# A change to a kernel

A Trainium2 kernel in raw Bass. Each change is traced through the code before it is run; then its result is given, and at the end why.

## The inputs

From the reference program:

~~~python
D_MODEL = 1024
BATCH = 1
SEQ = 512
DEPTH = 1
CHUNK = 64
A_HEADS = 8
A_HEAD_DIM = 64
A_WIDTH = A_HEADS * A_HEAD_DIM
A_LEFT_CHUNKS = 8
A_BAND = (A_LEFT_CHUNKS + 1) * CHUNK
REL_CLIP = 128
B_BLOCK = 128
B_GROUPS = 4
B_WIDTH = D_MODEL // 2
B_GROUP_DIM = B_WIDTH // B_GROUPS
C_WIDTH = D_MODEL // 2
C_BLOCKS = 8
C_BLOCK_DIM = C_WIDTH // C_BLOCKS
CONV_WIDTH = 4
LRU_C = 8.0
N_BRANCH = 3
IN_COLS = 3 * A_WIDTH + 2 * B_WIDTH + 2 * C_WIDTH + N_BRANCH * D_MODEL
N_GROUPS = 4
EXPERTS_PER_GROUP = 4
N_EXPERTS = N_GROUPS * EXPERTS_PER_GROUP
TOP_K = 2
D_EXPERT = D_MODEL // 2
EPS = 1e-6
kernel_name = 'hybrid_streaming_gated_trunk'
~~~

The reference program's inputs, by name, type and shape:

~~~text
x: float32 [1, 512, 1024]
norm1_g: float32 [1, 1024]
w_in: float32 [1, 1024, 6656]
b_gate: float32 [1, 3, 1024]
rel_bias: float32 [1, 8, 257]
sgu_norm_g: float32 [1, 512]
sgu_w: float32 [1, 4, 128, 128]
sgu_b: float32 [1, 4, 128]
conv_w: float32 [1, 4, 512]
conv_b: float32 [1, 512]
rg_wa: float32 [1, 8, 64, 64]
rg_ba: float32 [1, 512]
rg_wx: float32 [1, 8, 64, 64]
rg_bx: float32 [1, 512]
rg_lambda: float32 [1, 512]
w_branch: float32 [1, 3, 512, 1024]
w_out: float32 [1, 1024, 1024]
norm2_g: float32 [1, 1024]
router_grp_w: float32 [1, 1024, 4]
router_grp_b: float32 [1, 4]
router_exp_w: float32 [1, 1024, 16]
router_exp_b: float32 [1, 16]
exp_w_gate: float32 [1, 16, 1024, 512]
exp_w_up: float32 [1, 16, 1024, 512]
exp_w_down: float32 [1, 16, 512, 1024]
final_norm_g: float32 [1024]
~~~

## The kernel

This version passes the check below. Parts that the changes do not touch are left out, as marked.

~~~python
from collections import namedtuple
from contextlib import ExitStack
import concourse.bass as bass
from concourse import mybir
F32 = mybir.dt.float32
F32R = mybir.dt.float32r
BF16 = mybir.dt.bfloat16
I32 = mybir.dt.int32
ALU = mybir.AluOpType
ACT = mybir.ActivationFunctionType
AX = mybir.AxisListType
P = 128
TOK = 512
NT = TOK // P
D = 1024
KD = D // P
AW = 512
HEADS = 8
DH = AW // HEADS
CHUNK = 64
NPAIR = AW // P
CLIP = 128
LRU_C = 8.0
CONV = 4
NG = 4
EPG = 4
NE = NG * EPG
DE = D // 2
EPS = 1e-6
NEG = -1e30
Q0, K0, V0, U0, SV0, XG0, XR0, GL0 = (AW * i for i in range(8))
HI_SLOTS = 4
RAW_MIX = 4
AHEAD = 3
PER_PAIR = 5
PER_OUT = 9
B_SV = 0
B_V = 4
B_PAIR = 8
B_GATE = B_PAIR + PER_PAIR * NPAIR
B_OUT = B_GATE + PER_OUT * NPAIR
B_EXP = B_OUT + 8
PER_TILE = 12
PAIRED = 14
XR, KK, QQ, UU, XG = range(PER_PAIR)
BRANCH_ORDER = (2, 1, 0)
GROUPS = (((0, 3),), ((1, 3),), ((0, 1), (1, 1)), ((0, 2), (0, 0)), ((1, 2), (1, 0)))
TOGETHER = ((0, 1), (2,), (3, 4))
PER_ATT = len(GROUPS)
N_GROUPS = PER_ATT * NPAIR
LAST_STEP = N_GROUPS + 2
def parts(g):
    at, out = 0, []
    for h, i in GROUPS[g % PER_ATT]:
        out.append((h, i, at, P * (i + 1)))
        at += P * (i + 1)
    return out
PAR_LAM, PAR_CB, PAR_BA, PAR_BX, PAR_CW, PAR_GATE = (NPAIR * n for n in (0, 1, 2, 3, 4, 8))
N_PAR = PAR_GATE + 3 * KD
OVER = 7
MAX_TILES = NE + OVER
PER_EXPERT = TOK // P
SLOT_TILES = NE * PER_EXPERT + 1
ZERO_ROW = (SLOT_TILES - 1) * P
PLACED = (2, 3, 3)
BIG = 3.0e38
LO_DVE_0 = 32
LAST_BLOCKS = (((1, "g", 0, 0), (1, "g", 2, 0))
# ... lines 69 to 72 left out
def build(nc, a, out):
    slots = nc.dram_tensor("slots", [SLOT_TILES * P, D], F32, kind="Internal").ap()
    toep = nc.dram_tensor("toep", [HEADS, 3 * P], F32, kind="Internal").ap()
# ... lines 76 to 80 left out
    with ctx:
        def sem(name):
            return ctx.enter_context(nc.semaphore(name))
        def psum(name, shape, dt=F32):
            return ctx.enter_context(nc.psum_tensor(name, shape, dt))
        def sb(stack, name, shape, dt=F32):
            return stack.enter_context(nc.sbuf_tensor(name, shape, dt))
# ... lines 88 to 102 left out
        AREA_A, AREA_B = 30 * 256, 34 * 256
# ... lines 104 to 133 left out
        with ExitStack() as s2:
# ... lines 135 to 153 left out
            xT_lo = sb(s2, "xT_lo", [P, KD, P], F32R)
            hT_hi = sb(s2, "hT_hi", [P, DE // P, P], F32R)
            hT_lo = sb(s2, "hT_lo", [P, DE // P, P], F32R)
            silu = sb(s2, "silu", [P, DE])
# ... lines 158 to 162 left out
        def tile0_part(x, g):
            k = sum(PLACED[:g])
            return x[:, k:k + PLACED[g], :].rearrange("p k n -> p (k n)")
# ... lines 166 to 174 left out
        def score_home(g, h=0):
            return ps[:, (4, 5, 4 + h, 4, 5)[g % PER_ATT], :]
        def probsT_of(g):
            if g % 2 == 0:
                return probsT[:, :]
            return igate_decay[:, 0, :] if g // PER_ATT == NPAIR - 1 else macc[:, 1, :]
        def turned_x(t):
            return ps[:, 2 * t:2 * t + 2, :].rearrange("p a (b n) -> p (a b) n", n=P)
        def macc_of(k):
            return gate_buf[:, 3, :] if k % 2 == 0 else macc[:, 0, :]
        def probs_of(n):
            return probs_third[:, :] if n % 3 == 2 else probs[:, n % 3, :]
        one_hot = raw[:, 1, 0:NT * P]
        sel = first_lo[:, 0:NT, :]
        SUMS = ("acc0", "acc1", "acc2", "z0", "acc3", "z1", "second3", "z2", "z3")
        def summed(name):
            return SUMS.index(name) + 1
        def y_lo(t):
            return raw_mg[:, t, :]
        def y_hi(t):
            return raw_mg[:, 4 + t, :] if t < 3 else raw[:, 0, :]
        ps = psum("ps", [P, 8, 512])
        S = {n: sem(n) for n in (
# ... lines 198 to 208 left out
            "exp_in exp_done scattered tab "
            "x_even_in x_odd_in xT_ps xT_hi_done xT_done silu_done hid_done hT_ps hT_hi_done hT_done "
            "y_act y_even_stored y_odd_stored y_last_stored before_last_stored sel_ps sel_done z_ps "
            "y_sum y_sq y_stat y_rstd y_norm y_out dve_chain").split()}
        raw_in = [sem(f"raw_in{s}") for s in range(RAW_MIX)]
# ... lines 214 to 221 left out
        EVEN, ODD = (even_buf, even_in), (odd_buf, odd_in)
        def raw_buf(b):
            return raw[:, b % RAW_MIX, :] if b < B_EXP else even_buf[b - B_EXP]
        def landed(eng, b):
            if b < B_EXP:
                eng.wait_ge(raw_in[b % RAW_MIX], 16 * (b // RAW_MIX + 1))
            else:
                eng.wait_ge(even_in[b - B_EXP], 16)
        x_even, x_odd, y_even, y_odd = (xn2[:, n, :] for n in range(4))
        At = namedtuple("At", "i here here_count then then_count x x_in x_count y y_free y_count")
        def at_even(q):
            return At(2 * q, EVEN, 16 * q + 16, ODD, 16 * q + 16, x_odd, S["x_odd_in"], 16 * q + 16,
                      y_odd, S["y_odd_stored"], 16 * q)
        def at_odd(q):
            return At(2 * q + 1, ODD, 16 * q + 16, EVEN, 16 * q + 32, x_even, S["x_even_in"], 16 * q + 32,
                      y_even, S["y_even_stored"], 16 * q + 16)
        def at_last(n):
            count = 16 * (PAIRED // 2)
            return At(n + (PAIRED - 1), EVEN, n * 16 + count, EVEN, n * 16 + (count + 16),
                      x_even, S["x_even_in"], n * 16 + (count + 16), y_tile[:, :], S["y_last_stored"], n * 16)
        def loop_block(i, r):
            return i * PER_TILE + (B_EXP + 8 + r - PER_TILE)
        def place(at, r):
            (bufs, sems), count = (at.here, at.here_count) if r < PER_TILE else (at.then, at.then_count)
            return bufs[r % PER_TILE], sems[r % PER_TILE], count
        def lo_wait(eng, b):
            if b < B_EXP:
                eng.wait_ge(S["lo_pool"], b + 1)
            else:
                eng.wait_ge(S["lo_dve"], LO_DVE_0 + b - B_EXP + 1)
        def lo_wait_loop(eng, i, r):
            eng.wait_ge(S["lo_dve"], loop_block(i, r) - (B_EXP - 1 - LO_DVE_0))
        def split_hi(b):
            landed(nc.scalar, b)
            if b >= HI_SLOTS:
                nc.scalar.wait_ge(S["w_used"], b - HI_SLOTS + 1)
            nc.scalar.activation(w_hi[:, b % HI_SLOTS, :], raw_buf(b), ACT.Copy)\
                .then_inc(S["hi_act"], 1)
        def split_hi_loop(at, r):
            buf, landed_in, count = place(at, r)
            nc.scalar.wait_ge(landed_in, count)
            nc.scalar.wait_ge(S["w_used"], loop_block(at.i, r) - (HI_SLOTS - 1))
            nc.scalar.activation(w_hi[:, (8 + r) % HI_SLOTS, :], buf, ACT.Copy).then_inc(S["hi_act"], 1)
        def split_lo(eng, b):
            eng.wait_ge(S["hi_act"], b + 1)
            eng.tensor_tensor(w_lo[:, b % HI_SLOTS, :], raw_buf(b),
                              w_hi[:, b % HI_SLOTS, :].bitcast(F32), ALU.subtract)\
               .then_inc(S["lo_pool"] if b < B_EXP else S["lo_dve"], 1)
        def split_lo_loop(at, r):
            nc.vector.wait_ge(S["hi_act"], loop_block(at.i, r) + 1)
            nc.vector.tensor_tensor(w_lo[:, (8 + r) % HI_SLOTS, :], place(at, r)[0],
                              w_hi[:, (8 + r) % HI_SLOTS, :].bitcast(F32), ALU.subtract)\
               .then_inc(S["lo_dve"], 1)
        def pair_block(j, r):
            return B_PAIR + PER_PAIR * j + r
        def out_block(m, r):
            return B_GATE + PER_OUT * m + r
        def gate_steps(r):
            first = PER_ATT * (NPAIR - 1)
            return [first + r] if r < 6 else [first + 6, first + 7] if r == 6 else []
# ... lines 282 to 284 left out
            def rows2(w, k0, c0):
                return w[k0 * P:(k0 + 2) * P, c0:c0 + 512].rearrange("(k p) n -> p k n", p=P)
            def load(b, src, n_k):
                if b >= RAW_MIX:
                    lo_wait(sp, b - RAW_MIX)
                sp.dma_start(raw_buf(b).rearrange("p (k n) -> p k n", k=n_k), src).then_inc(raw_in[b % RAW_MIX], 16)
            def load_block(places, r, src):
                bufs, sems = places
                sp.dma_start(bufs[r].rearrange("p (k n) -> p k n", k=2), src).then_inc(sems[r], 16)
            def tile_source(e, before, r):
                if r < 4:
                    return rows2(w_g[e], 2 * r, 0)
                if r < 8:
                    return rows2(w_u[e], 2 * (r - 4), 0)
                return rows2(w_d[before], 2 * (r % 2), 512 * ((r - 8) // 2))
# ... lines 300 to 325 left out
            def cols(c0):
                return w_in[:, c0:c0 + P].rearrange("(k p) n -> p k n", p=P)
# ... lines 328 to 370 left out
            def load_rows(block, dst, landed_in, turned):
                sp.wait_ge(S["xT_ps"], turned)
                sp.dma_start(dst, slots[bass.ds(block * P, P), :]).then_inc(landed_in, 16)
            def rows_after(i, places):
                if places is EVEN:
                    load_rows((i + 1) * PER_EXPERT, x_odd, S["x_odd_in"], i)
                else:
                    load_rows((i + 1) * PER_EXPERT, x_even, S["x_even_in"], i)
# ... lines 379 to 484 left out
            def x2_power(t):
                pool.wait_ge(S["x2_stat"], t + 1)
                pool.tensor_tensor(stat[:, 5, t:t + 1], stat[:, 4, t:t + 1], minus_half[:, :], ALU.pow)\
                    .then_inc(S["x2_rstd"], 1)
# ... lines 489 to 502 left out
            def gather(k, dst, t):
                pool.indirect_dma_start(
                    dst, None, slots,
                    bass.IndirectOffsetOnAxis(ap=slot_idx[:, 2 * t + k:2 * t + k + 1], axis=0))\
                    .then_inc(got_in[k][t], 16)
# ... lines 508 to 519 left out
        def _(act):
            act.dma_start(g1_row[:, :], a["norm1_g"][0:1, :]).then_inc(S["g1_in"], 16)
            act.dma_start(probs[0:HEADS, 0, 0:2 * CLIP + 1], a["rel_bias"][0]).then_inc(S["relb_in"], 16)
            def x_square(t):
                act.wait_ge(x0_in[t], 16)
                if t > 0:
                    act.wait_ge(S["x0_sq_done"], t)
                act.activation(x0_sq[:, :], x0[:, t, :], ACT.Square, accum_out=stat[:, 0, t:t + 1])\
                   .then_inc(S["x0_sq_done"], 1)
            def x_hi(t):
                act.wait_ge(S["x0_turned"], t + 1)
                act.activation(xn_hi[:, :, t * P:(t + 1) * P], turned_x(t), ACT.Copy)\
                   .then_inc(S["xn_hi_done"], 1)
# ... lines 533 to 581 left out
            def attention(step):
                take_probsT(step - 3)
                exps(step - 1)
            def a_out_hi(jp):
                act.wait_ge(S["out_ps"], PER_ATT * (jp + 1))
                act.activation(br_hi[:, 0, jp, :], ps[:, 7, :], ACT.Copy).then_inc(S["a_hi"], 1)
            def take(b, dst, func):
                act.wait_ge(S["w_used"], b + 1)
                act.activation(dst, ps[:, b % 2, :], func).then_inc(S["taken"], 1)
            def c_hi(j):
                act.wait_ge(S["c_mid"], j + 1)
                act.activation(br_hi[:, 2, j, :], gx[:, :], ACT.Copy).then_inc(S["ch"], 1)
            def b_hi(j):
                act.wait_ge(S["b_mid"], j + 1)
                act.activation(br_hi[:, 1, j, :], gu[:, :], ACT.Copy).then_inc(S["bh"], 1)
# ... lines 597 to 660 left out
            def mg_hi_part(k):
                act.wait_ge(S["macc_done"], k + 1)
                act.activation(mg_hi[:, k, :], macc_of(k), ACT.Copy, scale=0.5).then_inc(S["mg_hi_done"], 1)
# ... lines 664 to 681 left out
                        for c in range(2):
                            mg_hi_part(2 * (m - 1) + c)
            for b in range(B_OUT + AHEAD, B_EXP):
                split_hi(b)
                if b == B_OUT + AHEAD:
                    for c in range(2):
                        mg_hi_part(KD - 2 + c)
            def x2_square(half, t):
                n = NT * half + t
                act.wait_ge(S["x2_done"], n + 1)
                if n > 0:
                    act.wait_ge(S["x2_sq"], n)
                act.activation(y_tile[:, 0:512], x_rows[:, t, 512 * half:512 * (half + 1)], ACT.Square,
                               accum_out=stat[:, 4 * half, t:t + 1]).then_inc(S["x2_sq"], 1)
            def take_turned(n):
                act.wait_ge(S["turned_ps"], n + 1)
                if n >= 4:
                    act.wait_ge(S["logits_ps"], n - 3)
                act.activation(quarters[:, n % 4, :], ps[:, 4, :], ACT.Copy).then_inc(S["turned_done"], 1)
            def x2_scale(t):
                act.wait_ge(S["x2_rstd"], t + 1)
                act.wait_ge(S["x2g_done"], NT + t + 1)
                act.activation(xn2[:, t, :], xn2[:, t, :], ACT.Copy, scale=stat[:, 5, t:t + 1])\
                   .then_inc(S["xn2_done"], 1)
            for t in range(NT):
                take_turned(t)
                x2_square(0, t)
            for t in range(NT):
                x2_square(1, t)
                if t == NT - 2:
                    split_hi(B_EXP)
                take_turned(NT + t)
                x2_scale(t)
                if t == NT - 2:
                    split_hi(B_EXP + 1)
                    split_hi(B_EXP + 2)
            def xT_hi_part(n, home=xT_hi):
                act.wait_ge(S["xT_ps"], n)
                act.activation(home[:, :, :].rearrange("p k n -> p (k n)"),
                               ps[:, 3:5, :].rearrange("p a n -> p (a n)"), ACT.Copy)\
                   .then_inc(S["xT_hi_done"], 1)
            def silu_part(used):
                act.wait_ge(S["w_used"], used)
                act.activation(silu[:, :], ps[:, 0, :], ACT.Silu).then_inc(S["silu_done"], 1)
            def hT_hi_part(n):
                act.wait_ge(S["hT_ps"], n)
                act.activation(hT_hi[:, :, :].rearrange("p k n -> p (k n)"), ps[:, 2, :], ACT.Copy)\
                   .then_inc(S["hT_hi_done"], 1)
            def y_part(used, at, block):
                n = at.i
                act.wait_ge(S["w_used"], used)
                act.wait_ge(at.y_free, at.y_count)
                act.activation(at.y, ps[:, 5:7, :].rearrange("p a n -> p (a n)"), ACT.Copy).then_inc(S["y_act"], 1)
                act.wait_ge(S["y_act"], n + 1)
                act.dma_start(slots[bass.ds(block * P, P), :], at.y).then_inc(at.y_free, 16)
            for name in ("y_even_stored", "y_odd_stored", "y_last_stored"):
                act.sem_inc(S[name], 16)
            act.sem_inc(S["y_act"], 1)
            split_hi(B_EXP + AHEAD)
            for g in range(3):
                act.wait_ge(S["xT0_ps"], g + 1)
                act.activation(tile0_part(xT_hi, g), ps[:, 5 + g, 0:P * PLACED[g]], ACT.Copy)\
                   .then_inc(S["xT0_hi_done"], 1)
                if g == 1:
                    act.wait_ge(S["exp_in"], 2)
                    act.activation(route[:, 4, 0:4 * NG], route[:, 3, 0:4 * NG], ACT.Exp)\
                       .then_inc(S["exp_done"], 1)
                    act.activation(route[:, 12, :], route[:, 10, :], ACT.Exp).then_inc(S["exp_done"], 1)
                    act.activation(att[:, 0, 0:1], minus_half[:, :], ACT.Silu)
            act.sem_inc(S["xT_hi_done"], 1)
            for r in range(1, 8):
                if r + AHEAD < 8:
                    split_hi(B_EXP + r + AHEAD)
                elif r + AHEAD == 8:
                    split_hi_loop(at_odd(0), 0)
                else:
                    split_hi_loop(at_odd(0), r + AHEAD - 8)
                if r == 4:
                    silu_part(B_EXP + 4)
                if r == 6:
                    xT_hi_part(2, first_hi)
            def tile(at, block=None, tile_index=None):
                i = at.i
                for r in range(PER_TILE):
                    split_hi_loop(at, r + AHEAD + 1)
                    if r == 3:
                        act.wait_ge(S["hid_done"], i)
                        silu_part(loop_block(i, 4))
                    if r == 4:
                        hT_hi_part(i)
                    if r == 6 and block is None:
                        block = block_of(tile_index)
                    if r == 8:
                        xT_hi_part(i + 2)
                y_part(loop_block(i, PER_TILE), at, block)
            def block_of(tile_index):
                return act.value_load(block_table[0:1, bass.ds(tile_index + 1, 1)], min_val=0,
                                      max_val=SLOT_TILES - 1)
            split_hi_loop(at_odd(0), AHEAD)
            tile(at_odd(0), 0)
            tile(at_even(1), PER_EXPERT)
            tile(at_odd(1), 2 * PER_EXPERT)
            act.wait_ge(S["tab"], 1)
            n_stop = act.value_load(tile_table[0:1, 0:1], min_val=NE - PAIRED, max_val=MAX_TILES - PAIRED)
            tiles = n_stop + PAIRED
            with act.Fori(2, PAIRED // 2) as q:
                tile(at_even(q), (2 * q - 1) * PER_EXPERT)
                tile(at_odd(q), 2 * q * PER_EXPERT)
            with act.Fori(1, n_stop) as n:
                tile(at_last(n), tile_index=n + (PAIRED - 2))
            def hT_hi_half(h):
                act.wait_ge(S["hT_ps"], tiles + h)
                act.activation(hT_hi[:, 2 * h:2 * h + 2, :].rearrange("p k n -> p (k n)"), ps[:, 2 + h, 0:2 * P], ACT.Copy)\
                   .then_inc(S["hT_hi_done"], 1)
            at = at_last(n_stop)
            hT_hi_part(at.i)
            for s in range(1, PER_TILE + 1):
                split_hi_loop(at, s + AHEAD)
                if s == 4:
                    act.wait_ge(S["sel_ps"], 1)
                    act.activation(sel.rearrange("p k n -> p (k n)"), ps[:, 4, :], ACT.Copy).then_inc(S["sel_done"], 1)
                if s == 6:
                    before_block = block_of(n_stop + (PAIRED - 2))
                    act.wait_ge(S["w_used"], loop_block(at.i, 6))
                    act.wait_ge(S["y_last_stored"], at.y_count)
                    act.activation(y_tile[:, :], ps[:, 5:7, :].rearrange("p a n -> p (a n)"), ACT.Copy)\
                       .then_inc(S["y_act"], 1)
                    act.wait_ge(S["y_act"], at.i + 1)
                    act.dma_start(slots[bass.ds(before_block * P, P), :], y_tile[:, :]).then_inc(S["before_last_stored"], 16)
                if s == 8:
                    act.wait_ge(S["hid_done"], at.i)
                    silu_part(loop_block(at.i, 8))
                if s == 10:
                    hT_hi_half(0)
            hT_hi_half(1)
            for c in range(2):
                act.wait_ge(S["w_used"], loop_block(tiles, 3 + c))
                act.activation(xT_hi[:, 4 * c:4 * c + 4, :].rearrange("p k n -> p (k n)"), ps[:, 5 + c, :], ACT.Copy)\
                   .then_inc(S["xT_hi_done"], 1)
            for t in range(NT):
                act.wait_ge(S["y_sum"], summed(f"z{t}"))
                if t > 0:
                    act.wait_ge(S["y_sq"], t)
                act.activation(xn2[:, 0, :], y_lo(t), ACT.Square, accum_out=stat[:, 6, t:t + 1])\
                   .then_inc(S["y_sq"], 1)
        @block.tensor
        def _(pe):
            def three(dst, hi_l, lo_l, hi_r, lo_r, start, stop):
                pe.matmul(dst, hi_l, hi_r, start=start, stop=False)
                pe.matmul(dst, hi_l, lo_r, start=False, stop=False)
                return pe.matmul(dst, lo_l, hi_r, start=False, stop=stop)
            def w(b, part):
                return (w_hi, w_lo)[part][:, b % HI_SLOTS, :]
            pe.wait_ge(S["ones_done"], 1)
            pe.wait_ge(S["g1_in"], 16)
            for n in range(2):
                mm = pe.matmul(ps[:, 6 + n, :], ones_row[:, :], g1_row[:, n * 512:(n + 1) * 512], start=True, stop=True)
            mm.then_inc(S["g1_spread"], 1)
            pe.wait_ge(S["ident_done"], 2)
            def turn_x0(t):
                pe.wait_ge(S["x0_norm"], NT if t == NT - 1 else t + 1)
                for k in range(KD):
                    mm = pe.transpose(ps[:, 2 * t + k // 4, (k % 4) * P:(k % 4 + 1) * P], x0[:, t, k * P:(k + 1) * P], ident[:, :])
                mm.then_inc(S["x0_turned"], 1)
            def rows_block(b, kp, lhs_hi, lhs_lo, bank):
                if b > 0:
                    lo_wait(pe, b)
                for t in range(NT):
                    if b == 0:
                        if t == 0:
                            turn_x0(0)
                            turn_x0(1)
                        elif t + 1 < NT:
                            turn_x0(t + 1)
                        if t == 0:
                            lo_wait(pe, b)
                        pe.wait_ge(S["xn_done"], t + 1)
                    for kk in range(2):
                        k = 2 * kp + kk
                        mm = three(ps[:, bank + t, :], lhs_hi[:, k, t * P:(t + 1) * P],
                                   lhs_lo[:, k, t * P:(t + 1) * P],
                                   w(b, 0)[:, kk * 512:(kk + 1) * 512], w(b, 1)[:, kk * 512:(kk + 1) * 512],
                                   k == 0, k == KD - 1)
                mm.then_inc(S["w_used"], 1)
            rows_block(B_SV, 0, xn_hi, xn_lo, 0)
            pe.wait_ge(S["chan_in"], 96)
            pe.transpose(ps[:, 6, 0:N_PAR], gx[0:N_PAR, 0:P], ident[0:N_PAR, 0:N_PAR])
            pe.wait_ge(S["sgu_raw"], 16)
            for g in range(4):
                mm = pe.transpose(ps[:, 7, g * P:(g + 1) * P], gu[:, g * P:(g + 1) * P], ident[:, :])
            mm.then_inc(S["sguT_ps"], 1)
            for kp in range(1, 4):
                rows_block(B_SV + kp, kp, xn_hi, xn_lo, 0)
            pe.wait_ge(S["sguT_done"], 1)
            for kp in range(4):
                rows_block(B_V + kp, kp, xn_hi, xn_lo, 4)
            def cols_piece(b, bank, ks):
                for k in ks:
                    mm = three(ps[:, bank, :], w(b, 0)[:, k * P:(k + 1) * P], w(b, 1)[:, k * P:(k + 1) * P],
                               xn_hi[:, k, :], xn_lo[:, k, :], k == 0, k == KD - 1)
                if ks[-1] == KD - 1:
                    mm.then_inc(S["w_used"], 1)
            def together(jp, which):
                rows = [[(PER_ATT * jp + n, i, at, w) for n in TOGETHER[which]
                         for hh, i, at, w in parts(n) if hh == h] for h in range(2)]
                return [(h, *x) for pair in zip(*rows) for h, x in enumerate(pair)]
            def key_pieces(jp, which):
                for (h0, *a), (h1, *b) in zip(together(jp, which)[0::2], together(jp, which)[1::2]):
                    w = a[-1]
                    piece = 2 * P if w > 2 * P else P
                    for k0 in range(0, w, piece):
                        for h, (g, i, at, _) in ((h0, a), (h1, b)):
                            yield h, g, i, at, k0, min(w, k0 + piece)
            def scores(step):
                jp, r = divmod(step, PER_ATT)
                which = [groups[0] for groups in TOGETHER].index(r) if r in (0, 2, 3) else None
                if which is None or not 0 <= jp < NPAIR:
                    return
                if r == 0:
                    pe.wait_ge(S["taken"], pair_block(jp, QQ) + 1)
                if step == 0:
                    pe.wait_ge(S["taken"], 8)
                else:
                    pe.wait_ge(S["biased"], step)
                for h, g, i, at, k0, k1 in key_pieces(jp, which):
                    rows, home = slice(h * DH, (h + 1) * DH), 0 if which == 1 else at
                    mm = pe.matmul(score_home(g, h)[:, home + k0:home + k1], qT[rows, jp % 2, i * P:(i + 1) * P],
                                   kT[rows, jp % 2, k0:k1], start=True, stop=True)
                mm.then_inc(S["scores_ps"], len(TOGETHER[which]))
            def turn_probs(g):
                if not 0 <= g < N_GROUPS:
# ... lines 913 to 937 left out
            def attention(step):
                times_v(step - 3)
                turn_probs(step - 2)
                scores(step)
# ... lines 942 to 1032 left out
            def totals():
                for u in range(NT):
                    mm = pe.matmul(ps[:, 2, 2 * NE:3 * NE], tri[:, 1, :], picked_bf[:, u, :],
                                   start=(u == 0), stop=(u == NT - 1))
                mm.then_inc(S["counts_ps"], 1)
# ... lines 1038 to 1056 left out
                    b = B_OUT + 4 + kp
                    if t == 0:
                        lo_wait(pe, b)
                    for kk in range(2):
                        k = 2 * kp + kk
                        mm = three(ps[:, t, :], mg_hi[:, k, t * P:(t + 1) * P], mg_lo[:, k, t * P:(t + 1) * P],
                                   w(b, 0)[:, kk * 512:(kk + 1) * 512], w(b, 1)[:, kk * 512:(kk + 1) * 512],
                                   k == 0, k == KD - 1)
                        if t == NT - 1 and kk == 1:
                            mm.then_inc(S["w_used"], 1)
                        elif k == KD - 1:
                            mm.then_inc(S["x2_ps"], 1)
                        for job, *which in beside.get((t, k), ()):
                            job(*which)
            counts(NT - 2)
            place0(0, 0)
            turn_half(1, NT - 1)
            place0(0, 1)
            half_logits(1, NT - 1)
            place0(0, 2)
            for g in range(3):
                place0(1, g)
            counts(NT - 1)
            place0(2, 0)
            place0(3, 0)
            for t in range(2, NT):
                place0(t, 1)
            def turn_x(rows, landed_in, count):
                pe.wait_ge(landed_in, count)
                for k in range(KD):
                    mm = pe.transpose(ps[:, 3 + k // 4, (k % 4) * P:(k % 4 + 1) * P],
                                      rows[:, k * P:(k + 1) * P], ident[:, :])
                mm.then_inc(S["xT_ps"], 1)
            def turn_h(n):
                pe.wait_ge(S["hid_done"], n)
                for k in range(DE // P):
                    mm = pe.transpose(ps[:, 2, k * P:(k + 1) * P], hid[:, k * P:(k + 1) * P], ident[:, :])
                mm.then_inc(S["hT_ps"], 1)
            def expert_block(slot, bank, k0, n_k, hi, lo):
                for kk in range(2):
                    k = k0 + kk
                    mm = three(ps[:, bank, :], hi[:, k, :], lo[:, k, :],
                               w_hi[:, slot, kk * 512:(kk + 1) * 512], w_lo[:, slot, kk * 512:(kk + 1) * 512],
                               k == 0, k == n_k - 1)
                mm.then_inc(S["w_used"], 1)
            for r in range(8):
                if r < 3:
                    pe.wait_ge(S["xT0_done"], r + 1)
                lo_wait(pe, B_EXP + r)
                expert_block(r % HI_SLOTS, r // 4, 2 * (r % 4), KD, xT_hi, xT_lo)
                if r == 0:
                    for t in range(2, NT):
                        place0(t, 2)
                    totals()
                    pe.sem_inc(S["xT_ps"], 1)
                if r == 5:
                    turn_x(x_odd, S["x_odd_in"], 16)
            def tile(at, hi=xT_hi, lo=xT_lo):
                i = at.i
                for r in range(PER_TILE):
                    if r == 0:
                        pe.wait_ge(S["xT_done"], i + 1)
                        pe.wait_ge(S["silu_done"], i)
                    if r == 4:
                        turn_h(i)
                    if r == 8:
                        turn_x(at.x, at.x_in, at.x_count)
                        pe.wait_ge(S["hT_done"], i)
                    lo_wait_loop(pe, i, r)
                    slot = (8 + r) % HI_SLOTS
                    if r < 8:
                        expert_block(slot, r // 4, 2 * (r % 4), KD, hi, lo)
                    else:
                        expert_block(slot, 5 + (r - 8) // 2, 2 * (r % 2), DE // P, hT_hi, hT_lo)
            tile(at_odd(0), first_hi, first_lo)
            tile(at_even(1))
            tile(at_odd(1))
            pe.wait_ge(S["tab"], 1)
            n_stop = pe.value_load(tile_table[0:1, 0:1], min_val=NE - PAIRED, max_val=MAX_TILES - PAIRED)
            tiles = n_stop + PAIRED
            with pe.Fori(2, PAIRED // 2) as q:
                tile(at_even(q))
                tile(at_odd(q))
            with pe.Fori(1, n_stop) as n:
                tile(at_last(n))
            def turn_h_half(h):
                pe.wait_ge(S["hid_done"], tiles + h)
                for k in range(2):
                    mm = pe.transpose(ps[:, 2 + h, k * P:(k + 1) * P], hid[:, (2 * h + k) * P:(2 * h + k + 1) * P],
                                      ident[:, :])
                mm.then_inc(S["hT_ps"], 1)
            def up_quarter(slot, bank, k0):
                for kk in range(4):
                    k = k0 + kk
                    mm = three(ps[:, bank, 0:256], xT_hi[:, k, :], xT_lo[:, k, :],
                               w_hi[:, slot, kk * 256:(kk + 1) * 256], w_lo[:, slot, kk * 256:(kk + 1) * 256],
                               k == 0, k == KD - 1)
                mm.then_inc(S["w_used"], 1)
            i = n_stop + (PAIRED - 1)
            pe.wait_ge(S["xT_done"], i + 1)
            pe.wait_ge(S["silu_done"], i)
            turn_h(i)
            pe.wait_ge(S["routed"], NT + 2)
            for t in range(NT):
                mm = pe.transpose(ps[:, 4, t * P:(t + 1) * P], one_hot[:, t * P:(t + 1) * P], ident[:, :])
            mm.then_inc(S["sel_ps"], 1)
            for s, (e, what, k0, c0) in enumerate(LAST_BLOCKS):
                lo_wait_loop(pe, i, s)
                slot = (8 + s) % HI_SLOTS
                if what == "g":
                    expert_block(slot, 0, k0, KD, xT_hi, xT_lo)
                elif what == "u":
                    up_quarter(slot, 1 if c0 == 0 else 7, k0)
                else:
                    if s == 2:
                        pe.wait_ge(S["hT_done"], i)
                    if s == PER_TILE:
                        pe.wait_ge(S["y_act"], tiles)
                        pe.wait_ge(S["hT_done"], tiles)
                    if s == PER_TILE + 2:
                        pe.wait_ge(S["hT_done"], tiles + 1)
                    expert_block(slot, 5 + c0 // 512, k0, DE // P, hT_hi, hT_lo)
                if s == 10:
                    turn_h_half(0)
                if s == PER_TILE:
                    turn_h_half(1)
            pe.wait_ge(S["sel_done"], 1)
            for t in range(NT):
                if t < NT - 1:
                    pe.wait_ge(got_in[1][t], 16)
                    for c in range(2):
                        if (t, c) == (2, 1):
                            pe.wait_ge(S["xT_done"], tiles + 1)
                        pe.matmul(ps[:, 2 * t + c, :], ident[:, :], y_hi(t)[:, 512 * c:512 * (c + 1)],
                                  start=True, stop=False)
                for c in range(2):
                    if t == 0:
                        pe.wait_ge(S["xT_done"], tiles + 1 + c)
                    for x in (xT_hi, xT_lo):
                        mm = pe.matmul(ps[:, 2 * t + c, :], sel[:, t, :],
                                       x[:, 4 * c:4 * c + 4, :].rearrange("p k n -> p (k n)"),
                                       start=(t == NT - 1 and x is xT_hi), stop=(x is xT_lo))
                mm.then_inc(S["z_ps"], 1)
        @block.vector
        def _(dve):
            chained = [0]
            def link(ins):
                chained[0] += 1
                ins.then_inc(S["dve_chain"], 1)
                dve.wait_ge(S["dve_chain"], chained[0])
            dve.sem_inc(S["lo_dve"], LO_DVE_0)
            dve.memset(ones_row[:, :], 1.0).then_inc(S["ones_done"], 1)
            dve.memset(wa_diag[:, :, :], 0.0).then_inc(S["consts_dve"], 1)
            dve.memset(wx_diag[:, :, :], 0.0).then_inc(S["consts_dve"], 1)
            dve.wait_ge(S["relb_in"], 16)
            dve.tensor_copy(probs[0:HEADS, 0, 2 * CLIP + 1:3 * P],
                            probs[0:HEADS, 0, 2 * CLIP:2 * CLIP + 1].to_broadcast([HEADS, P - 1]))\
               .then_inc(S["toep_filled"], 1)
            dve.wait_ge(S["g1_spread"], 1)
            g1_rows = ps[:, 6:8, :].rearrange("p a n -> p (a n)")
            def x_mean(t):
                dve.wait_ge(S["x0_sq_done"], t + 1)
                dve.tensor_scalar(stat[:, 0, t:t + 1], stat[:, 0, t:t + 1], 1.0 / D, EPS, ALU.mult, ALU.add)\
                   .then_inc(S["x0_stat"], 1)
            def x_lo(t):
                dve.wait_ge(S["xn_hi_done"], t + 1)
                dve.tensor_tensor(xn_lo[:, :, t * P:(t + 1) * P], turned_x(t),
                                  xn_hi[:, :, t * P:(t + 1) * P].bitcast(F32), ALU.subtract)\
                   .then_inc(S["xn_done"], 1)
            def x_normed(t):
                dve.wait_ge(S["x0_rstd"], t + 1)
                dve.scalar_tensor_tensor(out=x0[:, t, :], in0=x0[:, t, :], scalar=stat[:, 1, t:t + 1],
                                         in1=g1_rows, op0=ALU.mult, op1=ALU.mult)\
                   .then_inc(S["x0_norm"], 1)
            x_mean(0)
            x_normed(0)
            x_mean(1)
            x_normed(1)
            x_mean(2)
            x_lo(0)
            x_normed(2)
            x_mean(3)
            x_lo(1)
            x_normed(3)
            x_lo(2)
            x_lo(3)
            dve.wait_ge(S["sguT_ps"], 1)
            link(dve.tensor_copy(par[:, :], ps[:, 6, 0:N_PAR]))
            dve.tensor_copy(sgu_wT[:, :, :].rearrange("p g t -> p (g t)"), ps[:, 7, :])\
               .then_inc(S["sguT_done"], 1)
            lam = par[:, PAR_LAM:PAR_LAM + NPAIR]
            mag, e1, s1, s2, acc = (chan[:, n, :] for n in (0, 1, 4, 5, 6))
            link(dve.tensor_scalar(mag, lam, -1.0, None, ALU.mult))
            dve.tensor_tensor(mag, lam, mag, ALU.max).then_inc(S["sp_exp"], 1)
            dve.wait_ge(S["sp_exp"], 2)
            link(dve.tensor_scalar(s2, e1, 2.0, None, ALU.add))
            link(dve.reciprocal(s1, s2))
            link(dve.tensor_tensor(s1, s1, e1, ALU.mult))
            link(dve.tensor_tensor(s2, s1, s1, ALU.mult))
            terms = 9
            link(dve.tensor_scalar(acc, s2, 1.0 / (2 * terms + 1), 1.0 / (2 * terms - 1), ALU.mult, ALU.add))
            for n in range(terms - 2, -1, -1):
                link(dve.tensor_tensor(acc, acc, s2, ALU.mult))
                link(dve.tensor_scalar(acc, acc, 1.0 / (2 * n + 1), None, ALU.add))
            link(dve.tensor_tensor(acc, acc, s1, ALU.mult))
            link(dve.tensor_scalar(mag, lam, -1.0, 0.0, ALU.mult, ALU.max))
            link(dve.scalar_tensor_tensor(out=acc, in0=acc, scalar=2.0, in1=mag, op0=ALU.mult, op1=ALU.add))
            link(dve.tensor_scalar(chan[:, 3, :], acc, -LRU_C / 2, None, ALU.mult))
            dve.tensor_scalar(chan[:, 2, :], acc, LRU_C / 2, None, ALU.mult).then_inc(S["chan_done"], 1)
            link(dve.tensor_scalar(par[:, PAR_BA:PAR_BA + 2 * NPAIR], par[:, PAR_BA:PAR_BA + 2 * NPAIR], 0.5, None,
                                   ALU.mult))
            dve.tensor_scalar(par[:, PAR_GATE:N_PAR], par[:, PAR_GATE:N_PAR], 0.5, None, ALU.mult)\
               .then_inc(S["chan_done"], 1)
            dve.wait_ge(S["chan_done"], 2)
            link(dve.memset(xrT[:, 0:CONV - 1], 0.0))
            dve.wait_ge(S["sgu_in"], 32)
            for t in range(NT):
                dve.wait_ge(S["sv_sq"], t + 1)
                dve.tensor_scalar(stat[:, 2, t:t + 1], stat[:, 2, t:t + 1], 1.0 / AW, EPS, ALU.mult, ALU.add)\
                   .then_inc(S["sv_stat"], 1)
            for t in range(NT):
                dve.wait_ge(S["sv_rstd"], t + 1)
                dve.scalar_tensor_tensor(out=sv_rows[:, t, :], in0=sv_rows[:, t, :],
                                         scalar=stat[:, 3, t:t + 1], in1=sgu_g_sb[:, :],
                                         op0=ALU.mult, op1=ALU.mult).then_inc(S["sv_done"], 1)
            def bias_and_max(g):
                if not 0 <= g < N_GROUPS:
                    return
                jp, dst, sc = g // PER_ATT, probs_of(g), score_home(g)
                stats = att[:, g % 3, :]
                dve.wait_ge(S["scores_ps"], g + 1)
# ... lines 1288 to 1321 left out
            def attention(step):
                normalise(step - 2)
                bias_and_max(step - 1)
            def a_out_lo(jp):
                dve.wait_ge(S["a_hi"], jp + 1)
                dve.tensor_tensor(br_lo[:, 0, jp, :], ps[:, 7, :], br_hi[:, 0, jp, :].bitcast(F32),
                                  ALU.subtract).then_inc(S["a_ready"], 1)
# ... lines 1329 to 1352 left out
            def recurrence(j):
                dve.wait_ge(S["mult_done"], j + 1)
                link(dve.scalar_tensor_tensor(out=igate[:, :], in0=igate[:, :], scalar=0.5, in1=rgate[:, :],
                                              op0=ALU.mult, op1=ALU.mult))
                link(dve.tensor_tensor_scan(out=conv[:, :], data0=decay[:, :], data1=igate[:, :], initial=0.0,
                                            op0=ALU.mult, op1=ALU.add))
            def c_out(j):
                dve.wait_ge(S["taken"], pair_block(j, XG) + 1)
                dve.tensor_tensor(gx[:, :], gx[:, :], conv[:, :], ALU.mult).then_inc(S["c_mid"], 1)
# ... lines 1362 to 1419 left out
            def mg_lo_part(k):
                dve.wait_ge(S["mg_hi_done"], k + 1)
                dve.scalar_tensor_tensor(out=mg_lo[:, k, :], in0=macc_of(k), scalar=0.5,
                                         in1=mg_hi[:, k, :].bitcast(F32), op0=ALU.mult, op1=ALU.subtract)\
                   .then_inc(S["mg_done"], 1)
# ... lines 1425 to 1454 left out
            def spread(x, *shape):
                return x.unsqueeze(2).to_broadcast([P, *shape])
            def four(n):
                return route[:, 2, NT * n:NT * (n + 1)]
# ... lines 1459 to 1465 left out
            def x2_add(half, t):
                at = slice(512 * half, 512 * (half + 1))
                dve.tensor_tensor(x_rows[:, t, at], ps[:, t if half else 4 + t, :], x_rows[:, t, at], ALU.add)\
                   .then_inc(S["x2_done"], 1)
            def x2_weigh(half, t):
                at = slice(512 * half, 512 * (half + 1))
                dve.wait_ge(S["x2_done"], NT * half + t + 1)
                dve.tensor_tensor(xn2[:, t, at], x_rows[:, t, at], g2_rows[:, at], ALU.mult)\
                   .then_inc(S["x2g_done"], 1)
            def x2_mean(t):
                dve.wait_ge(S["x2_sq"], NT + t + 1)
                dve.scalar_tensor_tensor(out=stat[:, 4, t:t + 1], in0=stat[:, 4, t:t + 1], scalar=1.0 / D,
                                         in1=stat[:, 0, t:t + 1], op0=ALU.mult, op1=ALU.add)\
                   .then_inc(S["x2_stat"], 1)
# ... lines 1480 to 1518 left out
            def overflow_tiles(n, table, full):
                link(dve.tensor_tensor(weight, over, row(21 + n, NE, PER_EXPERT - 1), ALU.mult))
                link(dve.max(eight[:, 8 * n:8 * n + 8], weight.rearrange(flat)))
                dve.tensor_scalar(table[:, NE + 1:NE + 9], eight[:, 8 * n:8 * n + 8], -1.0,
                                  float(full), ALU.mult, ALU.add)
            def full_tables():
                overflow_tiles(1, tile_table, NE)
                dve.tensor_copy(block_table[:, 1:NE + 1], row(24, NE))
                dve.tensor_copy(tile_table[:, 1:NE + 1], row(23, NE)).then_inc(S["tab"], 1)
# ... lines 1528 to 1533 left out
            def last_tile_rows():
                for n in range(2):
                    link(dve.tensor_tensor(last_rows[:, n:n + 1], last_rows[:, n:n + 1], last_rows[:, 2:3], ALU.max))
                    dve.tensor_scalar(last_rows[:, n:n + 1], last_rows[:, n:n + 1], float(P), float(n * P),
                                      ALU.mult, ALU.add)
# ... lines 1539 to 1562 left out
            def choose_last():
                for t in range(NT):
                    last = dve.tensor_scalar(one_hot[:, t * P:(t + 1) * P], count_row[:, :], place_last[:, t:t + 1],
                                             None, ALU.is_equal)
                last.then_inc(S["routed"], 1)
            def shares_in():
                for n, (x, best, c, at) in enumerate(((logs[:, :, 0:NG], g_max, NG, 3),
                                                      (masked, e_max, NE, 10))):
                    dve.tensor_tensor(row(at, NT, c), x, spread(best, NT, c), ALU.subtract)\
                       .then_inc(S["exp_in"], 1)
# ... lines 1573 to 1581 left out
            def combine_weights():
                link(dve.tensor_tensor(total, w_first[:, 0, :], w_first[:, 1, :], ALU.add))
                link(dve.tensor_tensor(total, total, g_sum, ALU.mult))
                link(dve.reciprocal(total, total))
                for k in range(2):
                    link(dve.tensor_tensor(w_first[:, k, :], w_first[:, k, :], total, ALU.mult))
            x2_add(0, 0)
            dve.wait_ge(S["route_in"], 48)
            dve.tensor_tensor(router_w[:, :, :], router_w[:, :, :],
                              g2_col.unsqueeze(2).to_broadcast([P, KD, NG + NE]), ALU.mult)\
               .then_inc(S["consts_dve"], 1)
            for t in range(1, NT):
                x2_add(0, t)
            dve.memset(padded[:, :, NE:], BIG)
            link(dve.memset(rise[:, :, 0:1], -BIG))
            dve.wait_ge(S["g2_in"], 48)
            for t in range(NT):
                x2_weigh(0, t)
            dve.memset(start_bf[:, :], 1.0).then_inc(S["consts_dve"], 1)
            dve.wait_ge(S["consts_dve"], 4)
            dve.wait_ge(S["consts_pool"], 11)
            dve.tensor_copy(start_bf[0:1, :], route[0:1, 19, 0:NE]).then_inc(S["consts_dve"], 1)
            dve.wait_ge(S["x2_sq"], NT)
            link(dve.tensor_scalar(stat[:, 0, :], stat[:, 0, :], 1.0 / D, EPS, ALU.mult, ALU.add))
            for t in range(NT):
                if t < NT - 1:
                    dve.wait_ge(S["x2_ps"], t + 1)
                else:
                    dve.wait_ge(S["w_used"], B_EXP)
                x2_add(1, t)
                x2_weigh(1, t)
                x2_mean(t)
                if t == 0:
                    dve.wait_ge(S["logits_ps"], NT)
                    link(dve.tensor_copy(early, ps[:, 5, 0:NT * 32]))
                if t > 0:
                    send(t - 1)
                choose(t)
            send(NT - 1)
            def xT_lo_part(n, hi=xT_hi, lo=xT_lo):
                dve.wait_ge(S["xT_hi_done"], n)
                dve.tensor_tensor(lo[:, :, :].rearrange("p k n -> p (k n)"),
                                  ps[:, 3:5, :].rearrange("p a n -> p (a n)"),
                                  hi[:, :, :].rearrange("p k n -> p (k n)").bitcast(F32), ALU.subtract)\
                   .then_inc(S["xT_done"], 1)
            def hT_lo_part(n):
                dve.wait_ge(S["hT_hi_done"], n)
                dve.tensor_tensor(hT_lo[:, :, :].rearrange("p k n -> p (k n)"), ps[:, 2, :],
                                  hT_hi[:, :, :].rearrange("p k n -> p (k n)").bitcast(F32), ALU.subtract)\
                   .then_inc(S["hT_done"], 1)
            def hidden(used, n):
                dve.wait_ge(S["w_used"], used)
                dve.wait_ge(S["silu_done"], n)
                dve.tensor_tensor(hid[:, :], silu[:, :], ps[:, 1, :], ALU.mult).then_inc(S["hid_done"], 1)
            split_lo(dve, B_EXP)
            for g in range(3):
                if g > 0:
                    split_lo(dve, B_EXP + g)
                dve.wait_ge(S["xT0_hi_done"], g + 1)
                dve.tensor_tensor(tile0_part(xT_lo, g), ps[:, 5 + g, 0:P * PLACED[g]],
                                  tile0_part(xT_hi, g).bitcast(F32), ALU.subtract).then_inc(S["xT0_done"], 1)
                if g == 0:
                    shares_in()
            dve.sem_inc(S["xT_done"], 1)
            for r in range(3, 8):
                split_lo(dve, B_EXP + r)
            overflow_count()
            overflow_tiles(0, block_table, NE * PER_EXPERT)
            for r in range(AHEAD):
                split_lo_loop(at_odd(0), r)
                if r == 0:
                    xT_lo_part(2, first_hi, first_lo)
            hidden(B_EXP + 8, 1)
            def tile(at):
                i = at.i
                for r in range(PER_TILE):
                    split_lo_loop(at, r + AHEAD)
                    if r == 5:
                        hT_lo_part(i)
                    if r == 8:
                        dve.wait_ge(S["hT_ps"], i)
                        hidden(loop_block(i, 8), i + 1)
                    if r == 9:
                        xT_lo_part(i + 2)
            tile(at_odd(0))
            full_tables()
            last_tile()
            tile(at_even(1))
            last_tile_rows()
            gather_swaps()
            tile(at_odd(1))
            gather_order()
            tile(at_even(2))
            share_of(0)
            share_of(1)
            tile(at_odd(2))
            combine_weights()
            dve.wait_ge(S["tab"], 1)
            n_stop = dve.value_load(tile_table[0:1, 0:1], min_val=NE - PAIRED, max_val=MAX_TILES - PAIRED)
            tiles = n_stop + PAIRED
            with dve.Fori(3, PAIRED // 2) as q:
                tile(at_even(q))
                tile(at_odd(q))
            choose_last()
            with dve.Fori(1, n_stop) as n:
                tile(at_last(n))
            def hidden_half(h):
                at = slice(256 * h, 256 * (h + 1))
                dve.wait_ge(S["w_used"], loop_block(tiles, 2 * h - 2))
                dve.tensor_tensor(hid[:, at], silu[:, at], ps[:, 7 if h else 1, 0:256], ALU.mult)\
                   .then_inc(S["hid_done"], 1)
            def hT_lo_half(h):
                dve.wait_ge(S["hT_hi_done"], tiles + h)
                dve.tensor_tensor(hT_lo[:, 2 * h:2 * h + 2, :].rearrange("p k n -> p (k n)"), ps[:, 2 + h, 0:2 * P],
                                  hT_hi[:, 2 * h:2 * h + 2, :].rearrange("p k n -> p (k n)").bitcast(F32),
                                  ALU.subtract).then_inc(S["hT_done"], 1)
            at = at_last(n_stop)
            hT_lo_part(at.i)
            for s in range(PER_TILE + 1):
                if s == PER_TILE:
                    hT_lo_half(1)
                split_lo_loop(at, s + AHEAD)
                if s == 9:
                    dve.wait_ge(S["hT_ps"], at.i)
                    dve.wait_ge(S["silu_done"], tiles)
                    hidden_half(0)
                if s == 10:
                    hT_lo_half(0)
                    hidden_half(1)
            def first_sum(t):
                dve.wait_ge(got_in[0][t], 16)
                dve.scalar_tensor_tensor(out=y_lo(t), in0=y_lo(t), scalar=w_first[:, 0, t:t + 1],
                                         in1=x_rows[:, t, :], op0=ALU.mult, op1=ALU.add)\
                   .then_inc(S["y_sum"], 1)
            def second_sum(t):
                dve.wait_ge(got_in[1][t], 16)
                dve.wait_ge(S["y_sum"], summed(f"acc{t}"))
                dve.scalar_tensor_tensor(out=y_lo(t), in0=y_hi(t), scalar=w_first[:, 1, t:t + 1],
                                         in1=y_lo(t), op0=ALU.mult, op1=ALU.add).then_inc(S["y_sum"], 1)
            def last_sum(t):
                dve.wait_ge(S["z_ps"], t + 1)
                dve.wait_ge(S["y_sum"], summed(f"acc{t}" if t < NT - 1 else f"second{t}"))
                dve.scalar_tensor_tensor(out=y_lo(t), in0=ps[:, 2 * t:2 * t + 2, :].rearrange("p a n -> p (a n)"),
                                         scalar=w_first[:, 1, t:t + 1], in1=y_lo(t), op0=ALU.mult, op1=ALU.add)\
                   .then_inc(S["y_sum"], 1)
            def y_lo_half(c):
                dve.wait_ge(S["xT_hi_done"], tiles + 1 + c)
                dve.tensor_tensor(xT_lo[:, 4 * c:4 * c + 4, :].rearrange("p k n -> p (k n)"), ps[:, 5 + c, :],
                                  xT_hi[:, 4 * c:4 * c + 4, :].rearrange("p k n -> p (k n)").bitcast(F32),
                                  ALU.subtract).then_inc(S["xT_done"], 1)
            def last_mean(t):
                dve.wait_ge(S["y_sq"], t + 1)
                dve.tensor_scalar(stat[:, 6, t:t + 1], stat[:, 6, t:t + 1], 1.0 / D, EPS, ALU.mult, ALU.add)\
                   .then_inc(S["y_stat"], 1)
            def last_norm(t, at=slice(0, D)):
                dve.wait_ge(S["y_rstd"], t + 1)
                dve.scalar_tensor_tensor(out=y_lo(t)[:, at], in0=y_lo(t)[:, at], scalar=stat[:, 7, t:t + 1],
                                         in1=gf_rows[:, at], op0=ALU.mult, op1=ALU.mult)\
                   .then_inc(S["y_norm"], 1)
            dve.wait_ge(S["x_again"], 32)
            first_sum(0)
            y_lo_half(0)
            first_sum(1)
            y_lo_half(1)
            first_sum(2)
            last_sum(0)
            first_sum(3)
            last_sum(1)
            last_mean(0)
            second_sum(3)
            last_sum(2)
            last_mean(1)
            last_norm(0)
            last_sum(3)
            last_mean(2)
            last_norm(1)
            last_mean(3)
            last_norm(2)
            for c in range(2):
                last_norm(3, slice(512 * c, 512 * (c + 1)))
_INS = ("x", "norm1_g", "w_in", "b_gate", "rel_bias", "sgu_norm_g", "sgu_w", "sgu_b", "conv_w", "conv_b",
        "rg_wa", "rg_ba", "rg_wx", "rg_bx", "rg_lambda", "w_branch", "w_out", "norm2_g", "router_grp_w",
        "router_grp_b", "router_exp_w", "router_exp_b", "exp_w_gate", "exp_w_up", "exp_w_down", "final_norm_g")
def kernel(**inputs):
    import numpy as np
    import concourse.bacc as bacc
    from concourse.bass_utils import run_bass_kernel_spmd
    nc = bacc.Bacc("TRN2", target_bir_lowering=False, num_devices=1)
    arrays, args = {}, {}
    for name in _INS:
        x = np.ascontiguousarray(inputs[name])
        arrays[f"in_{name}"] = x
        args[name] = nc.dram_tensor(f"in_{name}", x.shape, mybir.dt.from_np(x.dtype), kind="ExternalInput").ap()
    out = nc.dram_tensor("out", (1, TOK, D), F32, kind="ExternalOutput").ap()
    build(nc, args, out)
    r = run_bass_kernel_spmd(nc, [arrays], core_ids=[0])
    return r.results[0]["out"]
~~~

## The check

Each version is built for the chip and then run in the instruction-level simulator with its race detector on. The run must end, and the outputs must be finite and agree with the reference within bounds. A version can fail by a data race, a semaphore race, a deadlock, NaN or inf, wrong values, a read of memory that it has not written, or a refusal by the build. The simulator fills memory that was never written with NaN and refuses most reads of bytes that still belong to an earlier tile.

## Change 1, to the kernel above

~~~diff
--- before.py
+++ after.py
@@ -794,7 +794,6 @@
                 act.activation(hT_hi[:, 2 * h:2 * h + 2, :].rearrange("p k n -> p (k n)"), ps[:, 2 + h, 0:2 * P], ACT.Copy)\
                    .then_inc(S["hT_hi_done"], 1)
             at = at_last(n_stop)
-            hT_hi_part(at.i)
             for s in range(1, PER_TILE + 1):
                 split_hi_loop(at, s + AHEAD)
                 if s == 4:
@@ -1696,6 +1695,8 @@
                                   hT_hi[:, 2 * h:2 * h + 2, :].rearrange("p k n -> p (k n)").bitcast(F32),
                                   ALU.subtract).then_inc(S["hT_done"], 1)
             at = at_last(n_stop)
+            dve.wait_ge(S["hT_ps"], at.i)
+            dve.tensor_copy(hT_hi[:, :, :].rearrange("p k n -> p (k n)"), ps[:, 2, :]).then_inc(S["hT_hi_done"], 1)
             hT_lo_part(at.i)
             for s in range(PER_TILE + 1):
                 if s == PER_TILE:
~~~

### Trace

1. The diff.
- Hunk 1 (ScalarE): removes `hT_hi_part(at.i)` with `at = at_last(n_stop)`. This drops the wait on `hT_ps`, the Copy activation from `ps[:, 2, :]` to `hT_hi`, and one increment of `hT_hi_done`.
- Hunk 2 (VectorE): adds `wait_ge(S["hT_ps"], at.i)` and a `tensor_copy` from `ps[:, 2, :]` to `hT_hi`, incrementing `hT_hi_done` by 1, placed before `hT_lo_part(at.i)`.

2. Numbers. Call i = at.i = n_stop + 13, and tiles = n_stop + 14 = i + 1. With n_stop = 2, i = 15; with n_stop = 9, i = 22. The loop tiles run 1..i-1, each with one `turn_h` and one `hT_hi_part`. So `hT_ps` and `hT_hi_done` stand at i-1 on entry to the tail.

3. Operand legality. The source is one PSUM bank, [128, 512] fp32, and it is the only PSUM input. The Trainium skill, PSUM, lets VectorE read PSUM and limits it to one PSUM tensor input. The destination is SBUF F32R, [128, 4·128]. VectorE already writes F32R in `hT_lo_part`, and writes `sgu_wT` by `tensor_copy`, though that dtype is not printed. Whether a `tensor_copy` rounds into F32R as the activation does, the Trainium skill does not say. If it does, `lo = ps - hi` is formed from the stored `hi`, so hi + lo still carries the value.

4. Is bank 2 filled before the copy? PE runs `turn_h(i)`, whose last transpose increments `hT_ps` to i, and VectorE waits for i. That wait closes the read. The next bank-2 write is `turn_h_half(0)`, behind `hid_done >= tiles`. That count comes from `hidden_half(0)`, later on the VectorE queue, and PE has also waited `hT_done >= i` at s == 2.

5. Can `turn_h(i)` be reached? It needs `xT_done >= i+1`, `silu_done >= i` and `hid_done >= i`. The VectorE ones come from `xT_lo_part(i+1)` and `hidden(..., i)` in tile i-1, both before the new wait. No cycle arises, and in the old code VectorE already blocked at this point through `hT_hi_done >= i`.

6. Write-after-read on `hT_hi`. PE read it in tile i-1, blocks r = 8..11. The new copy waits on `hT_ps >= i`, incremented by a transpose issued after those matmuls. The Trainium skill, TensorE, states that matmuls complete in program order. VectorE's own earlier read, `hT_lo_part(i-1)`, is covered by PE's wait `hT_done >= i-1` at r == 8, which precedes `turn_h(i)`.

7. Same-engine read. `hT_lo_part(i)` waits `hT_hi_done >= i` before it reads `hT_hi`, so the semaphore stands between the copy and the subtract.

8. Which increment is number i? `hT_hi_done` now has two producers. ScalarE's increment i-1 precedes `hT_done = i-1`, hence `turn_h(i)`, hence the VectorE increment, so that side is ordered. ScalarE's next increment is `hT_hi_half(0)`, behind `hT_ps >= tiles`, that is `turn_h_half(0)`, behind `hid_done >= i+1` from `hidden_half(0)`. VectorE issues that only after passing its wait `hT_hi_done >= i`. PE's wait `hT_done >= i` gives a second chain. Only the VectorE copy can meet the wait for i; later waits for i+1 and i+2 keep their counts.

9. Write-after-write on `hT_hi`. `hT_hi_half(0)` overwrites `hT_hi[:, 0:2]` after `turn_h_half(0)`. On PE that follows `hT_done >= i` and the down blocks from s == 2, finished by s = 5 (`loop_block(at.i, 6)`). The list LAST_BLOCKS is partly left out, and this order is unchanged by the diff.

10. What did ScalarE lose with `hT_ps >= i`? That wait told ScalarE that PE had finished all of tile i-1. The instruction just before it, `y_part(loop_block(i-1, 12), ...)`, waits `w_used` for the last block of tile i-1, which gives the same knowledge except for `turn_h(i)`. With n_stop ≥ 2 the last loop runs at least once, so that wait is always present.

11. ScalarE's following instructions. `split_hi_loop(at, s+3)` carries its own landed and `w_used` waits. The `sel` copy of bank 4 waits `sel_ps`, issued after `turn_h(i)`. `silu_part` waits `hid_done >= i` and `w_used`. None of these three touches bank 2 or `hid`.

12. Bank conflicts. ScalarE's earlier bank-2 read, `hT_hi_part(i-1)`, is ordered by step 8, and the next comes at s == 10. During the copy PE writes banks 4 and 0. Bank 2 has one user in that window.

13. Weighing. No race, cycle or count mismatch was found. The riskiest new access is the VectorE write of `hT_hi` read by the next VectorE instruction, closed by `dve.wait_ge(S["hT_hi_done"], n)`. The remaining doubt is the F32R destination of the copy at build or in precision. The forecast is a pass.

Verdict before the run: it passes the check (chance of passing: 85 in 100).

### Result

The version failed with a data race.

~~~text
PsumBankConflict: PSUM bank conflict (core 0): PE WRITE(ps) and the earlier Activation READ(ps) both use PSUM bank 5, partitions 0-31, and nothing orders them: the earlier instruction is Activation instruction #513 and engine PE is only synchronized with Activation instructions through #511.
Prior Instruction I-2273 : ACT Activation wait:S[y_last_stored]>=R[Activation_tmp_2179] out=[dt.float32@y_tile_set:[[1024, 128], [1, 1024]]] in=[dt.float32@ps_set+2560:[[4096, 128], [1, 1024]], 0, 1, 0] func=ActivationFunctionType.Copy  update:S[y_act]++1
Current Instruction I-5692 :  PE Matmult wait:S[hT_done]>=R[PE_tmp_5655] out=[dt.float32@ps_set+2560:[[4096, 128], [1, 512]]] in=[dt.float32r@w_hi_set+2048:[[4096, 128], [1, 512]], dt.float32r@hT_hi_set:[[512, 128], [1, 128]]] start_tensor_calc=True stop_tensor_calc=False tile_size=(128, 128) tile_position=(0, 0) 
~~~

## Trying a fix

The message pairs ScalarE's `y_part` of the last loop tile, i-1 (#513, reading banks 5 and 6), with PE's first down matmul of the tail, at s == 2, which writes bank 5 after waiting for `hT_done`. Before, `hT_hi_part(at.i)` stood after `y_part` on ScalarE. Its increment i of `hT_hi_done` released `hT_lo_part`, whose `hT_done` then told PE that the read was over. Removing that line set the fault off: the VectorE copy waits for `hT_ps`, a PE count, so `hT_done >= i` carries nothing about `y_part`, and PE knows ScalarE only through #511. Step 10 asked what ScalarE lost, not what PE lost. A repair must order PE's down blocks after `y_part`. Its own count does so: `y_act` starts at 1 and `y_part` of tile i-1 brings it to i. A PE wait at s == 2 covers bank 6 too and keeps the copy on VectorE.

~~~diff
--- before.py
+++ after.py
@@ -1169,4 +1169,5 @@
                 else:
                     if s == 2:
+                        pe.wait_ge(S["y_act"], i)
                         pe.wait_ge(S["hT_done"], i)
                     if s == PER_TILE:
~~~

`y_act >= i` is met exactly when `y_part` of tile i-1 has read banks 5 and 6, before any tail down block. That read needs only `w_used` of tile i-1 and an older store, so no cycle arises. The next `y_act` increment waits `w_used` at `loop_block(at.i, 6)`, after the new wait, so the semaphore is ordered. The loops keep their own chain. What remains is a second lost order behind this one, or the copy into F32R. Chance of passing: 88 in 100.

The patched version passed the check.

The run confirms that the y_act wait closes the reported conflict and that no second fault shows; the patched version was not run on a chip. The patch cures the fault and keeps the copy on VectorE. It gives up only freedom that the kernel before the change did not have either. The forecast's "That read needs only `w_used` of tile i-1 and an older store" is too narrow: `y_part` also stands behind the rest of tile i-1 on ScalarE, such as `split_hi_loop(at, r + AHEAD + 1)` with its landed wait. None of the printed waits there depends on the tail's down blocks.

## Why change 1 failed

The rule is in the Trainium skill, PSUM: two engines on one bank × quadrant at once raise `PSUM_COLLISION` and give wrong reads, so on a chip the run could end with that error and wrong rows when the timing overlaps (not run). In the changed version, PE's other printed waits up to `s == 2` (`silu_done >= i`, `xT_done >= i+1`, `hid_done >= i`, `routed >= NT + 2` and the `lo_dve` waits for `s` of 0 to 2) lead only to ScalarE work issued before `y_part`.

The trace in hindsight. No step visited bank 5 as written at `s == 2`. Step 10 asked "What did ScalarE lose with `hT_ps >= i`?", covering only the removed wait. It names `y_part` as "The instruction just before it", but does not note that it reads `ps[:, 5:7, :]`, which `expert_block(slot, 5 + c0 // 512, ...)` overwrites. It was assumed that `hT_done >= i` still meant the same once its source changed engine. The printed `pe.wait_ge(S["y_act"], tiles)` at `s == PER_TILE`, with no counterpart at `s == 2`, pointed at the gap, which the patched version fills.

Step 12 limited the conflict search to bank 2. Step 13 rested on it, and its forecast of a pass was wrong: the riskiest point was the lost order on bank 5, not the new write of `hT_hi`. The counts in steps 2 and 8 hold.

To carry over. When an instruction that increments a semaphore moves to another engine, list what stood before it on the old engine's queue and check whether any downstream waiter relied on that increment to be ordered after those accesses, PSUM reads of other banks included.
